# A change to a kernel

A Trainium2 kernel in Tile. Each change is traced through the code before it is run; then its result is given, and at the end why.

## The inputs

From the reference program:

~~~python
D_MODEL = 1024
BATCH = 1
SEQ = 512
DEPTH = 1
N_META = 16
D_FF = 2816
RET_HEADS = 4
RET_DK = 256
RET_DV = 512
RET_CHUNK = 128
ATT_HEADS = 8
ATT_DH = 128
IDX_HEADS = 8
IDX_DH = 64
TOPK_MAX = 256
DSA_QBLOCK = 32
ROPE_THETA = 10000.0
EPS = 1e-6
RET_QK = RET_HEADS * RET_DK
RET_V = RET_HEADS * RET_DV
ATT_W = ATT_HEADS * ATT_DH
IDX_Q = IDX_HEADS * IDX_DH
IN_SPLITS = (RET_QK, RET_QK, RET_V, RET_V, ATT_W, ATT_W, ATT_W, IDX_Q, IDX_DH, IDX_HEADS, D_MODEL, D_MODEL)
D_IN = sum(IN_SPLITS)
kernel_name = 'hybrid_retention_dsa_macaron'
_drawn_inputs = setup_inputs
def setup_inputs(seed: int = 0) -> dict:
    key = jax.random.key(seed)
    ks = jax.random.split(key, 16)
    f32 = jnp.float32
    def dense(k, fan_in, fan_out):
        return jax.random.normal(k, (DEPTH, fan_in, fan_out), f32) * fan_in ** -0.5
    def gain(k, shape):
        return 1.0 + 0.02 * jax.random.normal(k, shape, f32)
    return {
        'x': jax.random.normal(ks[0], (BATCH, SEQ, D_MODEL), f32),
        'meta_tokens': jax.random.normal(ks[1], (N_META, D_MODEL), f32),
        'ffn1_norm': gain(ks[2], (DEPTH, D_MODEL)),
        'ffn1_w_gate': dense(ks[3], D_MODEL, D_FF),
        'ffn1_w_up': dense(ks[4], D_MODEL, D_FF),
        'ffn1_w_down': dense(ks[5], D_FF, D_MODEL),
        'mix_norm': gain(ks[6], (DEPTH, D_MODEL)),
        'w_in': dense(ks[7], D_MODEL, D_IN),
        'w_ret_out': dense(ks[8], RET_V, D_MODEL),
        'w_att_out': dense(ks[9], ATT_W, D_MODEL),
        'w_mix_out': dense(ks[10], D_MODEL, D_MODEL),
        'ffn2_norm': gain(ks[11], (DEPTH, D_MODEL)),
        'ffn2_w_gate': dense(ks[12], D_MODEL, D_FF),
        'ffn2_w_up': dense(ks[13], D_MODEL, D_FF),
        'ffn2_w_down': dense(ks[14], D_FF, D_MODEL),
        'final_norm': gain(ks[15], (D_MODEL,)),
    }
def setup_inputs(seed=0):
    import zlib
    import numpy as np
    out = dict(_drawn_inputs(seed))
    spreads = {}
    factors = {'ffn1_norm': 5.001, 'mix_norm': 3.563, 'ffn2_norm': 7.467, 'final_norm': 2.86}
    for name, (base, spread) in spreads.items():
        noise = np.random.default_rng([zlib.crc32(name.encode()), seed]).standard_normal(out[name].shape)
        drawn = base * np.exp(spread * noise) if base else spread * noise
        out[name] = __import__('jax').numpy.asarray(drawn.astype(out[name].dtype))
    for name, factor in factors.items():
        out[name] = (out[name] * factor).astype(out[name].dtype)
    return out
~~~

## The kernel

This version passes the check below. Parts that the changes do not touch are left out, as marked.

~~~python
import math
from contextlib import ExitStack
import numpy as np
import concourse.bass as bass
import concourse.tile as tile
from concourse import mybir
from concourse.masks import make_identity
from concourse._compat import with_exitstack
F32 = mybir.dt.float32
F32R = mybir.dt.float32r
AF = mybir.ActivationFunctionType
ALU = mybir.AluOpType
PSUM = bass.MemoryType.PSUM
DRAM = bass.MemoryType.DRAM
P = 128
D = 1024
KD = D // P
S = 512
NM = 16
T = S + NM
# ... lines 21 to 28 left out
DV = 512
AH = 8
# ... lines 31 to 37 left out
OFF_RQ, OFF_RK, OFF_RV, OFF_RG = 0, 1024, 2048, 4096
# ... lines 39 to 68 left out
def kernel_body(ctx: ExitStack, tc: tile.TileContext, x, meta, g1, wg1, wu1, wd1, gm,
# ... lines 70 to 73 left out
    wg1, wu1, wd1, w_in = wg1[0], wu1[0], wd1[0], w_in[0]
# ... lines 75 to 77 left out
    def pool(name, bufs=1, space=None, side=None):
# ... lines 79 to 81 left out
        return tc.tile_pool(name=name, bufs=bufs, reuse_waits="tile", **kw)
    cpool = ctx.enter_context(tc.tile_pool(name="cpool", bufs=1))
    xpool = ctx.enter_context(tc.tile_pool(name="xpool", bufs=1))
    wpool = ctx.enter_context(tc.tile_pool(name="wpool", bufs=2))
    dpool = ctx.enter_context(tc.tile_pool(name="dpool", bufs=1, space=DRAM))
# ... lines 87 to 104 left out
        raw = wpool.tile([P, 2048], F32, tag="raw", name="raw", bufs=2)
# ... lines 106 to 133 left out
        def next(self):
            i = self.at
            self.at += 1
            j = i % self.step
            if j == 0:
                n = min(self.step, self.n - i) * P
                c = self.c0 + i * P
                self.raw = load_w(self.src[: self.nk * P, c : c + n], self.nk, n)
            return split_w(self.raw[:, :, j * P : (j + 1) * P])
    xs_now = {}
    def new_x(k, at=0):
# ... lines 145 to 150 left out
    REAL = slice(NM, T)
# ... lines 152 to 156 left out
    tp = {}
    def tmp():
        if tp.get("make"):
            return tp["make"]()
        return tp["pool"].tile([P, T], F32, tag="tmp", name="tmp", bufs=tp["bufs"])
# ... lines 162 to 200 left out
    R = cpool.tile([P, T], F32, name="R", tag="R", bufs=2)
    late = {}
    ssum2 = cpool.tile([P, T], F32, name="ssum2", tag="ssum2")
# ... lines 204 to 212 left out
    wx = dpool.tile([4, P, 8, S], F32, name="wx")
# ... lines 214 to 217 left out
    wrows1, wrows = (w[F0 * P : F1 * P, :].rearrange("(k two p) c -> two p k c", two=2, p=P) for w in (wd1, wd2))
    BLOCK_SUMS = ((1, 2, 1, ALU.add), (2, 0, 2, ALU.subtract), (0, 1, 0, ALU.subtract), (3, 3, 0, ALU.subtract))
    BLOCKS = ((0, C1), (1, C2), (0, C2), (1, C1))
# ... lines 221 to 233 left out
    def steps_through(steps, ahead=None):
# ... lines 235 to 268 left out
    class Sevens:
# ... lines 270 to 273 left out
        def wsum(self):
            return self.sums.tile([P, 4 * self.n], F32, tag="wsum", name="wsum", bufs=2)
# ... lines 276 to 389 left out
        def pair_steps(self, f, soon):
# ... lines 391 to 403 left out
            def take_up(i, ps, other):
# ... lines 405 to 407 left out
                tiles = u.rearrange("p (a b) t -> p a (b t)", a=2)
# ... lines 409 to 435 left out
    if True:
# ... lines 437 to 465 left out
        half = (slice(0, D // 2), slice(D // 2, D))
# ... lines 467 to 477 left out
        first_raw = [wpool.tile([P, 2048], F32, tag="raw", name="raw", bufs=2)[:, : KD * P]
                     .rearrange("p (k c) -> p k c", k=KD) for _ in range(2)]
        lo, hi = slice(0, 4), slice(4, 8)
        for cs, ks in zip(half, (lo, hi)):
# ... lines 482 to 491 left out
        def turned(h, ks):
# ... lines 493 to 528 left out
        tp.update(pool=st_pool, bufs=3)
        gap(fp, GAP1)
        sums = fp.tile([P, 5], F32, tag="sums", name="sums")
# ... lines 532 to 631 left out
        tp.update(pool=nrms.enter_context(pool("nrm", 1, side="right")), bufs=3)
        with tc.manual_schedule(engines=BUSY):
# ... lines 634 to 647 left out
            ts = s1.spare("h", "t")
# ... lines 649 to 666 left out
            ts = s1.spare("h", "t")
# ... lines 668 to 678 left out
        def down(f0, nf, taken_by, order=range(KD), load=load_w):
            raws = {}
            steps = []
            for c in order:
# ... lines 683 to 687 left out
                def run(w, lower, c=c):
                    ps = [s1.bank("psd")[:, :TH] for _ in range(2)]
                    mm3([(ps[0], one), (ps[1], two)], w, lambda k: s1.hid[f0 + k], nf)
                    lower()
                    s1.catch_up()
                    for p_, sl in zip(ps, (one, two)):
                        nc.vector.scalar_tensor_tensor(hT[c][:, sl], p_, 0.5, hT[c][:, sl], ALU.mult, ALU.add)
                    taken_by(c)
                    s1.next_sum4()
# ... lines 697 to 726 left out
        def one_row(tag):
            return cpool.tile([P, T], F32, tag=tag, name="hraw", bufs=2 if tag == "R" else 1)
        def spill1(f, u):
            k = (f - F0) // 2
            all4 = hidp.tile([P, 2, TX], F32, tag=turn(room_tags), name="ts")[:, :, :T].rearrange("p a (b t) -> p a b t", b=2)
            ts = [all4[:, i // 2, i % 2] for i in range(4)]
# ... lines 733 to 738 left out
        blocks = {}
# ... lines 740 to 750 left out
            t = hidp.tile([P, S], F32, tag="wq", name="wq")
# ... lines 752 to 779 left out
        def product1(tag, src, which, pool_of, taken, onto=None):
            steps, ws = [], []
            for j in range(4):
# ... lines 783 to 786 left out
                            wpool.tile([P, 2048], F32, tag="raw", name="raw", bufs=2)
# ... lines 788 to 801 left out
                def run(w, lower, j=j, d=d):
                    if j == 0 and onto is None:
                        streams[tag] = [unit[pool_of].tile([P, S], F32, tag="bank", name=f"ps{tag}")[:, :TH] for _ in range(4)]
                    if (tag, j) == ("Q", 0):
                        ahead[0] = 4
                    pss = streams[onto or tag]
                    h, l = (d["xp"][:, i] for i in range(2))
                    first, last = j == 0 and onto is None, j == 3
                    parts = [finish(*i) for i in FINISHED.get((tag, j), ())]
                    begun = 2 - len(parts)
                    for c in range(4):
                        for k in range(2):
                            for i, (a, m) in enumerate(((w[0], h), (w[0], l), (w[1], h))):
                                nc.tensor.matmul(pss[c], a[:, k, c * P : (c + 1) * P], m[:, k, :],
                                                 start=first and k == 0 and i == 0, stop=last and k == 1 and i == 2,
                                                 skip_group_check=onto is not None)
                        if c == 0:
                            lower()
                        if last:
                            taken(c, pss[c])
                        if c == 1:
                            s1.catch_up()
                        if 0 <= c - begun < len(parts):
                            parts[c - begun][0]()
                        if 0 <= c - 2 - begun < len(parts):
                            parts[c - 2 - begun][1]()
# ... lines 828 to 835 left out
        def begin_sums(c):
            if c == 0:
                late["R"] = cpool.tile([P, T], F32, name="R2", tag="R", bufs=2)
# ... lines 839 to 848 left out
        steps = down(0, 4, keep_sums)
# ... lines 850 to 897 left out
                nc.vector.scalar_tensor_tensor(hT[k], hT[k], gains[:, 1, k : k + 1], late["R"], ALU.mult, ALU.mult)
        bq = {(r, c): hT4[r - 1][:, :, (first, second)[c - 1]] for r in (1, 2) for c in (1, 2)}
        ts = {}
# ... lines 901 to 911 left out
        def early_step(i):
# ... lines 913 to 917 left out
            def run(w, lower):
                if i == 0:
                    enter_mixer()
                if i > 6:
                    outs, ps = halves(mm_tile("psrk"))
                elif i == 4:
                    ps = mm_tile("psik")[:, :S]
                    outs = [(ps, sl)]
                else:
                    ps = sm_tile("psiq" if i < 4 else "psrq")[:, : sl.stop - sl.start]
                    outs = [(ps, sl)]
                mm3(outs, w, xs, KD)
                early_ps[i] = ps
                lower()
                beside[i]()
# ... lines 933 to 971 left out
        def bring():
            for i, (at, width, n) in enumerate(((ret_k, 576, T), (ret_q, S, S))):
                t = hall(i, "rqk")
                at.extend(tuple(t[:, (2 * j + i) * width :][:, :n] for j in range(2)) for i in range(2))
            for i in range(2):
                nc.sync.dma_start(ret_k[i][0].bitcast(F32), fk[i])
                nc.sync.dma_start(ret_q[i][0].bitcast(F32), fs[:, 1 + i, :])
                tables.append(out_tile())
                nc.sync.dma_start(tables[i], rope[2, i])
# ... lines 981 to 1001 left out
        class Values:
# ... lines 1003 to 1012 left out
            def sums(self, n, j):
# ... lines 1014 to 1029 left out
            def leave(self, i, half, r):
                nc.gpsimd.dma_start(vst[2 * self.u + i, :, :, 2 * half : 2 * half + 2, :].rearrange("p c b d -> p c (b d)"),
# ... lines 1032 to 1036 left out
            def last_tokens(self):
                ps = sm_tile("psvl")
                for i, qs in enumerate((("11", "12"), ("21", "22"))):
# ... lines 1040 to 1052 left out
            def steps(self, nxt, beside):
# ... lines 1054 to 1056 left out
                def step(i):
                    n, name, bank_ = self.PRODUCTS[i // 2]
                    j, onto = i % 2 * 2, i // 2 in (2, 4, 5, 6)
                    def pre():
                        if i in early_sums:
                            self.sums(*early_sums[i])
                    def run(w, lower):
                        if i in (0, 6):
                            t_ = mm_tile(f"psv{bank_}")
                            d[bank_] = [t_[:, :S], t_[:, S:]]
                            d[bank_ + "w"] = t_
                        if i == 2:
                            d["Z"] = [sm_tile("psvZ") for _ in range(2)]
                        for t in range(2):
                            for k in range(2):
                                xh, xl = self.tokens(name, j + k, t)
                                for m, (a, b) in enumerate(((xh, w[0]), (xl, w[0]), (xh, w[1]))):
                                    nc.tensor.matmul(d[bank_][t], a, b[:, k, :], start=not onto and j + k + m == 0,
                                                     stop=j + k == 3 and m == 2, skip_group_check=onto)
                            if t == 0:
                                lower()
                        if i == 2:
                            self.last_tokens()
                        if i in (1, 5, 7):
                            d[i] = room("part")
                            nc.scalar.activation(self.by_columns(d[i]), self.by_tokens(d[bank_ + "w"]), AF.Copy)
                        if i == 3:
                            for t in range(2):
                                r = self.by_columns(d[1])[:, t]
                                nc.vector.tensor_tensor(r, d["Z"][t].rearrange("p (c d) -> p c d", c=4), r, ALU.add)
                            self.leave(0, 0, d[1])
                        if i == 9:
                            self.take("X", d[7])
                            self.leave(1, 1, d[7])
                        if i == 11:
                            self.take("Y", d[5])
                            self.leave(0, 1, d[5])
                        if i == 13:
                            r = room("part")
                            nc.scalar.activation(self.by_columns(r), self.by_tokens(d["Xw"]), AF.Copy)
                            self.leave(1, 0, r)
                        if i in beside:
                            beside[i]()
                        if nxt and i in after:
                            nxt.load(after[i])
                    return (pre, lambda: q[n][:, j : j + 2], run, XO)
                return [step(i) for i in range(14)]
        def gate_step(c0, i):
            raw = {}
            def pre():
                raw[0] = load_w(w_in[:, c0 : c0 + P], KD, P)
            def run(w, lower):
                ps = sm_tile("psgate")
                mm3([(ps, REAL)], w, xs, KD)
                lower()
                t = room("gate")[:, :S]
                nc.scalar.activation(t, ps, AF.Sigmoid)
                nc.gpsimd.dma_start(gd[i], t)
            return (pre, lambda: raw[0], run, 0)
# ... lines 1116 to 1121 left out
        blocks["now"] = bring_two(0) + bring_first(0)
        pool_order(wx1[3, :, 0, :], wrows1[1][:, 0, C1])
        pipe = steps_through(steps, ahead)
        with tc.manual_schedule(engines=BUSY):
# ... lines 1126 to 1151 left out
            s1.add_t(4, s1.quarter(2, 1), s1.ts[2])
            for _ in range(3):
# ... lines 1154 to 1156 left out
            for _ in range(n_busy - 8):
# ... lines 1158 to 1166 left out
            for _ in range(n_dense - n_busy - 4):
# ... lines 1168 to 1175 left out
    def rope_swap(ps, cos, sin, half, n, eng=nc.gpsimd):
        a, b = tmp(), tmp()
        av, bv = a[:, :n], b[:, :n]
        for r in range(0, P, 2 * half):
            lo, hi = slice(r, r + half), slice(r + half, r + 2 * half)
# ... lines 1181 to 1186 left out
    def index_steps():
# ... lines 1188 to 1192 left out
        for j in (3, 2, 1):
            n = P * (j + 1)
            for h0 in range(0, IH, 2):
                qh, ql = iqh[:, h0 // 2, :], iql[:, h0 // 2, :]
                qs = slice((j - 1) * P, j * P)
                pair = [sm_tile("pssc") for _ in range(2)]
                for i, (a, b) in enumerate(((qh, ikh), (qh, ikl), (ql, ikh))):
                    for ps, r in zip(pair, (0, 64)):
                        nc.tensor.matmul(ps[:, :n], a[r : r + 64, qs], b[r : r + 64, :n], start=i == 0, stop=i == 2)
                rels = [tmp() for _ in pair]
                for rel, ps in zip(rels, pair):
                    nc.scalar.activation(rel[:, :n], ps[:, :n], AF.Relu)
                for h, rel in enumerate(rels, h0):
                    nc.vector.scalar_tensor_tensor(
                        score[j], rel[:, :n], wt[:, j, h : h + 1],
                        caus[:, S - n :] if h == 0 else score[j], ALU.mult, ALU.add)
                yield
    def select_steps():
        for j in range(4):
            nc.gpsimd.memset(bias[j][:, :NM], 0.0)
        nc.gpsimd.tensor_copy(bias[0][:, NM:], caus[:, S - P :])
        for j in (3, 2, 1):
            for _ in range(TOPK // 8):
                top = bp.tile([P, 8], F32, tag="top", name="top", bufs=2)
                nc.vector.max(top, score[j])
                nc.vector.match_replace(score[j], top, score[j], MARK)
                yield
# ... lines 1220 to 1225 left out
    def tails(p, n):
        tp.update(v=stacked(p, "vtail", S), p=stacked(p, "ptail", n))
    def split_values(i, parts):
# ... lines 1229 to 1233 left out
        return [(parts[0][:, c, :], parts[1][:, c, :], tp["v"][:TR, c * P : (c + 1) * P]) for c in range(4)]
    def place_tails(i):
        for r, part in ((0, 0), (32, 0), (64, 1)):
            nc.gpsimd.dma_start(tp["v"][r : r + NM].bitcast(F32).rearrange("q (c d) -> q c d", c=4),
                                vd[i, part].rearrange("(c q) d -> q c d", q=32)[:NM])
    def split_rows(src, t, order):
        nc.scalar.activation(t[:NM], src, AF.Copy)
        at = [32 * i for i in range(1, 3) if order[i] == "h"][0]
# ... lines 1242 to 1247 stand in the diff
    def tanh_half(t, ps):
        nc.scalar.activation(t, ps, AF.Tanh, scale=0.5)
    def gate(cols, gp):
# ... lines 1251 to 1267 left out
    if True:
        TT = nc.vector.tensor_tensor
        heads = [dict(t=[], sg=[], o=[]) for _ in range(RH)]
        def bring_index():
# ... lines 1272 to 1282 left out
            for i, t in enumerate((cosi, sini)):
# ... lines 1284 to 1289 left out
            nc.sync.dma_start(caus, causal)
            for i, t in enumerate((cos, sin)):
# ... lines 1292 to 1313 left out
        def values_in(h):
# ... lines 1315 to 1319 left out
            heads[h]["vs"] = [(parts[0][:, c, :], parts[1][:, c, :], tp["v"][:TR, c * P : (c + 1) * P]) for c in range(4)]
            for low in lows:
                low()
        def rope_pieces(pa, pb, cs, sn, n, at):
# ... lines 1324 to 1328 left out
            yield
            b = new(pb, sn)
            yield
            TT(a, a, b, ALU.subtract)
            low = in_two(a, *at[0])
            yield
            a = new(pb, cs)
            yield
            b = new(pa, sn)
            yield
# ... lines 1339 to 1341 left out
            yield
            low()
            yield
        def some(steps_, n):
            for _ in range(n):
                next(steps_)
        def decayed(h):
# ... lines 1349 to 1351 left out
            for kb in range(5):
                kn = P if kb < 4 else NM
                n = S - KQ[kb]
                ps = sm_tile("psst")
                ks = slice(kb * P, kb * P + kn)
                for k in range(2):
                    for i, (a, b) in enumerate(((rk[k][0], rq[k][0]), (rk[k][0], rq[k][1]), (rk[k][1], rq[k][0]))):
                        nc.tensor.matmul(ps[:kn, :n], a[:, ks], b[:, KQ[kb] :],
                                         start=k == 0 and i == 0, stop=k == 1 and i == 2)
                t = tmp()
                u0 = UB + NM + KQ[kb] - kb * P
                TT(t[:kn, :n], ps[:kn, :n], u[:kn, u0 : u0 + n], ALU.mult)
                low()
                if kb < 4:
                    ph = rt.tile([P, wide(n)], F32R, tag=f"ph{kb}", name="ph")[:, :n]
                    pl = rt.tile([P, wide(n)], F32R, tag=f"pl{kb}", name="pl")[:, :n]
                    low = in_two(t[:, :n], ph, pl)
                    prob.append((ph, pl))
                else:
                    split_rows(t[:NM, :NM], tp["p"][:, :NM], "hlh")
            heads[h]["prob"] = prob
        def weighted(ps, vb, prob):
            for kb in range(4):
                vh, vl = (part[:, kb * P : (kb + 1) * P] for part in vb[:2])
                ph, pl = prob[kb]
                for i, (a, b) in enumerate(((vh, ph), (vh, pl), (vl, ph))):
                    nc.tensor.matmul(ps[:, KQ[kb] :], a, b, start=kb == 0 and i == 0, stop=False)
            nc.tensor.matmul(ps[:, KQ[4] :], vb[2], tp["p"][:TR, :NM], start=False, stop=True)
        def weigh(h, c):
# ... lines 1381 to 1386 left out
            if c % 2 == 0:
                d["to"] = rt.tile([P, 2, S], F32, tag="to", name="to", bufs=2)
            t = d["to"][:, c % 2, :]
# ... lines 1390 to 1399 left out
        def norm_sums(h):
# ... lines 1401 to 1405 left out
            nc.vector.tensor_scalar(ms[:, :4], col[:, :4], 1.0 / DV, EPS, ALU.mult, ALU.add)
            r = d["rcol"] = rt.tile([P, 5], F32, tag="rcol", name="rcol", bufs=2)
            nc.gpsimd.tensor_tensor(r[:, :4], ms[:, :4], mhalf[:, :4], ALU.pow)
        def norm_diag(h):
            d = heads[h]
            diag = tmp()[:, :S]
            d["diag"] = hi, lo = [tmp()[:, :S].bitcast(F32R) for _ in range(2)]
# ... lines 1413 to 1415 left out
        def norm_all(h):
            d = heads[h]
            ps = sm_tile("psn")
            for i, part in enumerate(d["diag"]):
# ... lines 1420 to 1435 left out
        def tiles(key, src, c0, n, nk=KD, width=P):
            def one(i):
                def pre():
                    if i % 2 == 0:
                        m = min(2, n - i) * width
                        raws[key, i] = load_w(src[: nk * P, c0 + i * width : c0 + i * width + m], nk, m)
                return pre, lambda: raws[key, i // 2 * 2][:, :, i % 2 * width : (i % 2 + 1) * width]
            return [one(i) for i in range(n)]
        picks = {}
        def pick(n):
            for _ in range(n):
# ... lines 1447 to 1449 left out
        def proj(name, sl, between, behind):
            def run(w, lower):
                if sl is None:
                    outs, ps = halves(mm_tile(name))
                else:
                    ps = sm_tile(name)
                    outs = [(ps, sl)]
                mm3(outs, w, xs, KD, between=between)
                lower()
                behind(ps)
            return run
        def steps_of(tiles_, runs, *how):
            return [(*t, r, 0, *how) for t, r in zip(tiles_, runs)]
        THREE = ((2, pair), (4, pair), (7, pair))
        def gates_of(h):
# ... lines 1465 to 1484 left out
            def behind_3(ps):
# ... lines 1486 to 1490 left out
                    picks["steps"] = select_steps()
                elif h == 1:
                    for _ in picks["pairs"]:
                        pass
# ... lines 1495 to 1498 left out
            sums, spread = (6, lambda: norm_sums(p)), (4, lambda: norm_all(p))
            inside = [()] * 4
            if h == 1:
                parts = [(2, lambda c=c: two_normed_parts(p, c)) for c in (0, 2)]
                inside = [((1, pair), (4, pair), sums), ((1, pair), spread, (6, pair)),
                          ((1, pair), parts[0], (4, pair), (6, pair)), ((1, pair), parts[1], (4, pair), (6, pair))]
            elif h:
                some_picks = (3, lambda: pick(1))
                inside = [(sums,), (spread,), (some_picks,), (some_picks,)]
            runs = [proj("psrg", REAL, i, b) for i, b in zip(inside, (behind_0, behind_1, behind_2, behind_3))]
            if h == 0:
                run0 = runs[0]
                def first(w, lower):
# ... lines 1512 to 1518 stand in the diff
            def q0(ps):
                pss["qa"] = ps
                if h == 1:
# ... lines 1522 to 1544 left out
            return (steps_of(tiles(("rq", h), w_in, OFF_RQ + h * DK, 2), [proj("psrq", REAL, (), q0), proj("psrq", REAL, (), q1)])
                    + steps_of(tiles(("rk", h), w_in, OFF_RK + h * DK, 2), [proj("psrk", None, (), k0), proj("psrk", None, inside, k1)]))
        def outputs(h, beside):
            def step(i):
                def run(w, lower):
                    if h == 0 and i == 0:
                        ixs.close()
                        ap = accs.enter_context(pool("acc", 1, side="right"))
                        acc_r.extend(ap.tile([P, S], F32, tag=f"accr{c}", name=f"accr{c}") for c in range(KD))
                        vr["pool"] = vrs.enter_context(pool("vraw", 1, side="right"))
                    if i == 0:
                        if h + 1 < RH:
                            new_decay(h + 1)
                            place_tails(h + 1)
                        if h + 1 < RH:
                            heads[h + 1]["raw"] = fetch_values(h + 1, vraw())
                    pss = [sm_tile("psro") for _ in range(2)]
                    rounds = [(j, 0, 4) for j in range(2)] if i else [(j, k, k + 2) for k in (0, 2) for j in range(2)]
                    for n, (j, k0, k1) in enumerate(rounds):
                        ps = pss[j]
                        mm3([(ps, slice(0, S))], [t[:, k0:k1, j * P : (j + 1) * P] for t in w],
                            lambda k: heads[h]["o"][k0 + k], k1 - k0, k0 == 0, True, k0 > 0)
                        if n == 0:
                            lower()
                            beside(i)
                        if k1 < 4:
                            continue
                        a = acc_r[2 * i + j]
                        if h == 0:
                            nc.scalar.activation(a, ps, AF.Copy)
                        else:
                            TT(a, ps, a, ALU.add)
                    if i == 3 and h + 1 < RH:
                        decayed(h + 1)
                        if h + 2 == RH:
                            attention_tables()
                        values_in(h + 1)
                return run
            how = ("dma",) if h + 1 == RH else ()
            return steps_of(tiles(("ro", h), w_ro[h * DV : (h + 1) * DV, :], 0, 4, DV // P, 2 * P),
                            [step(i) for i in range(4)], *how)
# ... lines 1586 to 1592 left out
        def attention_tables():
            for j, later in enumerate(("", "later ")):
# ... lines 1595 to 1597 left out
            for i, t in enumerate(("cos", "sin")):
# ... lines 1599 to 1616 left out
        def last_2(ps):
            first_kq.append(ps)
            low = norm_diag(p)
            pick(1)
# ... lines 1621 to 1626 stand in the diff
            n = 4 - (h == p)
            more += queries_keys(h) + gates[:n] + outputs(h - 1, beside_outputs(h - 1)) + gates[n:]
        more += steps_of(tiles("gr", w_in, OFF_GR + 2 * P, 2), [proj("psgate", REAL, (), last_0), proj("psgate", REAL, (), last_1)])
        more += steps_of(tiles("ak", w_in, OFF_AK, 1), [proj("psak", None, ((3, lambda: norm_sums(p)),), last_2)])
        more += steps_of(tiles("aq", w_in, OFF_AQ, 1), [proj("psaq", REAL, ((1, lambda: norm_all(p)), (2, lambda: two_normed_parts(p, 0)),
                                                                                  (3, lambda: two_normed_parts(p, 2))), last_3)])
        def beside_last(i):
# ... lines 1634 to 1638 left out
            if i == 2:
                for c, t in enumerate(last_gates, 2):
# ... lines 1641 to 1643 left out
        more += steps_of(tiles("gr4", w_in, OFF_GR + 4 * P, 1), [proj("psgate", REAL, (), first_kq.append)], "dma")
# ... lines 1645 to 1658 left out
        def attention_steps(kind, what, tiles_):
            def step(i, t):
                return (t[0], lambda: in_parts(t[1]()), lambda w, lower: at_step[kind](*what, i, w, lower), 0)
            return [step(i, t) for i, t in enumerate(tiles_)]
        def gate_for(kind, h):
            c = gates_left.pop(0)
            return attention_steps(kind, (h, *c), tiles(c, w_in, {"ga": OFF_GA, "gr": OFF_GR}[c[0]] + c[1] * P, 1))
        more = attention_steps("first", (), tiles(("gr", 5), w_in, OFF_GR + 5 * P, 1))
        for h in range(AH):
            if h + 1 < AH:
                for kind, c0 in (("query", OFF_AQ), ("key", OFF_AK)):
                    more += attention_steps(kind, (h,), tiles((kind, h), w_in, c0 + (h + 1) * P, 1))
                if h == 0:
                    more += gate_for("gate", h)
            else:
# ... lines 1674 to 1679 stand in the diff
        with tc.manual_schedule(engines=BUSY):
            for _ in range(4):
                next(pipe)
        dense.close()
        later.close()
        tp["make"] = None
        sel = ExitStack()
        bp = sel.enter_context(pool("bp", 1, side="right"))
        bias = [bp.tile([P, NM + P * (j + 1)], F32, tag=f"bias{j}", name=f"bias{j}") for j in range(4)]
        score = [None] + [bp.tile([P, P * (j + 1)], F32, tag=f"score{j}", name=f"score{j}") for j in range(1, 4)]
        caus = bp.tile([P, S], F32, tag="caus", name="caus")
        gap(bp, 8)
# ... lines 1692 to 1702 left out
        wt = bp.tile([P, 4, IH], F32, tag="wt", name="wt")
        rts = ExitStack()
        rt = rts.enter_context(pool("rt"))
        tp.update(pool=rt, bufs=4)
        gap(rt, 16)
        tails(rt, 64)
        ixs_at = [rt.tile([P, 2, S], F32, tag="to", name="ixs", bufs=2).rearrange("p a t -> p (a t)") for _ in range(2)]
# ... lines 1710 to 1712 left out
        ia, ib = ixs_at[0::2], ixs_at[1::2]
        ka, kb_ = tmp(), tmp()
        with tc.manual_schedule(engines=BUSY):
            while "begun" not in at_step:
# ... lines 1717 to 1743 stand in the diff
    with pool("ao") as ao:
# ... lines 1745 to 1751 stand in the diff
            scale = DH**-0.5
            TT, act = nc.vector.tensor_tensor, nc.scalar.activation
            kq, ad, pending = {"k": att["k"], "q": att["q"]}, {}, []
# ... lines 1755 to 1758 left out
            def rope_parts(ps, cs, sn, n):
                a, b = tmp()[:, :n], tmp()[:, :n]
                TT(a, ps, cs, ALU.mult)
                yield
                act(b[64:], ps[:64], AF.Copy)
                act(b[:64], ps[64:], AF.Copy)
                yield
                TT(b, b, sn, ALU.mult)
                TT(a, a, b, ALU.add)
                yield a
            def scores(q, k):
                done = []
                m = at.tile([P, 4, 4], F32, tag="stat", name="stat", bufs=2)
                for j in (2, 1, 0, 3):
# ... lines 1773 to 1780 left out
                    for i, (a, b) in enumerate(((q[0], k[0]), (q[0], k[1]), (q[1], k[0]))):
# ... lines 1782 to 1795 left out
            def turned(j, n, s, m):
                if "z" not in ad:
                    z = ad["z"] = hall(0, "turned", F32)[:, : 17 * P].rearrange("p (b j q) -> p b j q", j=4, q=32)
                    for i in range(3):
                        nc.gpsimd.memset(z[:, 4 * i + 5 : 16, i, :], 0.0)
                z = ad["z"]
# ... lines 1802 to 1806 left out
            def trip(h):
                z, d = ad["z"], pt[h % 2]
# ... lines 1809 to 1811 left out
                last = at.tile([NM, NM], F32, tag="last", name="last", bufs=2)
                nc.gpsimd.dma_start(last, z[P - NM :, 16, 3, NM:])
                ad["next"] = (d, last)
            def fetch(h):
# ... lines 1816 to 1823 stand in the diff
            def come_back(kbs):
                raws_, last = ad["trip"]
                lows = []
                for kb in kbs:
                    raw = raws_[kb]
                    j0 = max(kb - 1, 0)
                    v = raw.rearrange("p (a j q) -> p j a q", a=4, j=4)[:, j0:]
                    w = S - j0 * P
                    off = -(KQ[kb] - j0 * P) % 64
                    both = []
                    for c in "hl":
                        t = at.tile([P, wide(off + w)], F32R, tag=f"pt{c}{kb}", name=f"pt{c}")[:, off : off + w]
                        both.append(t.rearrange("p (j a q) -> p j a q", a=4, q=32))
                    lows.append(in_two(v, *both))
                    ad["parts"][kb] = [t.rearrange("p j a q -> p (j a q)")[:, KQ[kb] - j0 * P :] for t in both]
                if 3 in kbs:
                    t = tp["p"][:, :NM]
                    for at_ in (0, 64):
                        act(t[at_ : at_ + NM], last, AF.Copy)
                    lows.append(lambda: TT(t[32 : 32 + NM], last, t[:NM].bitcast(F32), ALU.subtract))
                return lows
            def weigh_v(h):
# ... lines 1846 to 1855 stand in the diff
                pending.clear()
# ... lines 1857 to 1864 stand in the diff
                    normed(*one_)
                lower()
                for one_ in done:
                    turned(*one_)
# ... lines 1869 to 1885 left out
            def values_raw(i):
                src = vst[i].rearrange("p c b d -> p c (b d)")
                parts = ad["values"] = [v[:, 4 * i - 16 : 4 * i - 12, :] for v in vo]
                nc.gpsimd.dma_start(parts[0], src)
            def values_parts(i):
                src, parts = vst[i].rearrange("p c b d -> p c (b d)"), ad["values"]
# ... lines 1892 to 1894 left out
                vs.extend((parts[0][:, c, :], parts[1][:, c, :], tp["v"][:TR, c * P : (c + 1) * P]) for c in range(4))
# ... lines 1896 to 1903 left out
            def query_step(h, i, w, lower):
                def query():
                    ps = ad["q"] = sm_tile("psaq")
                    mm3([(ps, REAL)], w, xs, KD)
                half_scores(h, lower, query)
            def key_step(h, i, w, lower):
                parts, ps = halves(mm_tile("psak"))
                ad["k"] = ps
                mm3(parts, w, xs, KD)
                rope_ = rope_parts(ad["q"], cos[:, REAL], sin[:, REAL], S)
# ... lines 1914 to 1929 left out
            def gate_step_(h, kind, c, i, w, lower):
                catch_up()
                ad["taken"] = gate_product(kind, c, w, lambda: sm_tile("psga"))
# ... lines 1933 to 1939 left out
            def weighed_gate(h, kind, c, i, w, lower):
                taken = gate_product(kind, c, w, lambda: sm_tile("psga"))
                if "taken" in ad:
                    ad.pop("taken")()
# ... lines 1944 to 1956 stand in the diff
                    taken()
                    lower()
                    low()
                    ad["later"] = [lower]
                else:
                    catch_up()
                    lower()
# ... lines 1964 to 1973 stand in the diff
                    values_parts(5)
                if h == 4:
                    place_tails(5)
            def out_step(i, w, lower):
# ... lines 1978 to 1985 left out
            at_step.update({"first": first_step, "query": query_step, "key": key_step, "gate": gate_step_,
                            "scored gate": scored_gate, "weighed gate": weighed_gate, "out": out_step})
            vs = []
            place_tails(4)
            with tc.manual_schedule(engines=BUSY):
# ... lines 1991 to 1997 stand in the diff
        mg = []
        with pool("ou") as ou:
            tp.update(pool=ou, bufs=3)
            for c in range(2):
# ... lines 2002 to 2005 left out
            for c in range(KD):
# ... lines 2007 to 2021 left out
                if c in doubled:
                    nc.scalar.activation(mh, t, AF.Copy, scale=0.5)
                    nc.vector.scalar_tensor_tensor(ml, t, 0.5, mh.bitcast(F32), ALU.mult, ALU.subtract)
# ... lines 2025 to 2035 stand in the diff
    hTok = [hpool.tile([P, D], F32, tag=f"hTok{b}", name=f"hTok{b}") for b in range(4)]
    ssum3 = hpool.tile([P, S], F32, tag="ssum3", name="ssum3")
    R3 = hpool.tile([P, S], F32, tag="R3", name="R3")
    s2 = Sevens(S, S, wg2, wu2)
    s2.sums = ctx.enter_context(pool("sums2", 1))
    with pool("om") as ou:
        tp.update(pool=ou, bufs=3)
# ... lines 2043 to 2071 left out
        ps0 = [sm_tile("psg") for _ in range(2)]
# ... lines 2073 to 2080 left out
        for _ in norm:
            pass
# ... lines 2083 to 2085 left out
    R = R3
    mixps.close()
    with pool("hid2") as hidp, ExitStack() as later:
# ... lines 2089 to 2096 left out
        ts, pr = s2.spare("h", "t"), s2.spare("l", "pr")
        with tc.manual_schedule(engines=BUSY):
            psus = [tile_of(w, "psu")]
            w = split_w(raw0[:, :, P:])
            st = [s2.gate_of(ps0[i], ts[:, i, :], R) for i in range(2)]
# ... lines 2102 to 2105 left out
            s2.normed(0, R)
# ... lines 2107 to 2111 left out
            s2.normed(1, R)
# ... lines 2113 to 2116 left out
            ts = s2.spare("h", "t")
            st = [s2.gate_of(pss[0], ts[:, 0, :], R)]
            s2.add_t(2, s2.quarter(2, 2), s2.ts[1])
# ... lines 2120 to 2124 left out
            st.append(s2.gate_of(pss[1], ts[:, 1, :], R))
# ... lines 2126 to 2128 left out
        def products(ps, b, k, w, j, first, last, onto=False):
            h, l = s2.hid[k]
            bs = slice(b * P, (b + 1) * P)
            for i, (a, m) in enumerate(((h, w[0]), (h, w[1]), (l, w[0]))):
                nc.tensor.matmul(ps, a[:, bs], m[:, j, :], start=first and i == 0, stop=last and i == 2,
                                 skip_group_check=onto)
        def down(f0, nf, n, taken_by):
            d = {}
            steps = []
            for at in range(n):
# ... lines 2139 to 2141 left out
                        d["raw"] = wpool.tile([P, 2048], F32, tag="raw", name="raw", bufs=2).rearrange("p (k c) -> p k c", k=4)
# ... lines 2143 to 2145 left out
                def run(w, lower, c=c, k0=k0):
                    if k0 == 0:
                        d["ps"] = [s2.bank("psd") for _ in range(4)]
                    for b in range(4):
                        for k in range(k0, k0 + 2):
                            products(d["ps"][b], b, f0 + k, w, k - k0, k == 0, k == nf - 1)
                        if b == 1:
                            lower()
                            s2.catch_up()
                    if k0 == nf - 2:
                        for b in range(4):
                            add_sums(b, slice(c * S, (c + 1) * S), d["ps"][b])
                            taken_by(b, c)
                    s2.next_sum4()
                steps.append((pre, lambda at=at: d[at], run))
            return steps, d
        def keep(b, c):
            pass
        fin = {}
        def square_sum(b, i, cs):
            junk = fin["p"].tile([P, 512], F32, tag="junk", name="junk", bufs=2)
            nc.scalar.activation(junk[:, : cs.stop - cs.start], hTok[b][:, cs], AF.Square,
                                 accum_out=fin["sums"][:, b, i : i + 1])
        def mean(b, i, last):
            at = fin["sums"][:, b, i : i + 1]
            nc.vector.tensor_scalar(at, at, 1.0 / D, fin["sums"][:, b, i - 1 : i] if i else EPS, ALU.mult, ALU.add)
# ... lines 2172 to 2175 left out
        def mean_square(b, i, cs):
            h, at = hTok[b][:, cs], fin["sums"]
# ... lines 2178 to 2180 left out
        def root(b, i):
            r = fin["p"].tile([P, 1], F32, tag="fr", name="fr", bufs=4)
            nc.gpsimd.tensor_tensor(r, fin["sums"][:, b, i : i + 1], mhalf[:, 0:1], ALU.pow)
# ... lines 2184 to 2187 left out
        def finish(b, i, cs, last=False):
# ... lines 2189 to 2201 left out
        def spill(f, u):
            k = (f - F0) // 2
            ts = hidp.tile([P, 2, S], F32, tag=turn(room_tags), name="ts").rearrange("p a (b t) -> p (a b) t", b=2)
            for i, (a, b) in enumerate(((u[:, 1], u[:, 0]), (u[:, 3], ts[:, 0]), (u[:, 3], u[:, 1]), (u[:, 2], ts[:, 1]))):
                nc.gpsimd.tensor_tensor(ts[:, i], a, b, ALU.subtract)
            for i, t in enumerate((u, ts)):
                nc.gpsimd.dma_start(hx[4 * i : 4 * i + 4, :, k, :].rearrange("o p t -> p o t"), t)
        s2.spill = {f: (lambda u, f=f: spill(f, u)) for f in range(F0, F1, 2)}
        def part_raw():
            i = turn(raw_tags)
            if i == 0:
                return cpool.tile([P, T], F32, tag="R", name="hraw", bufs=2)[:, :S]
            if i == 1:
                return cpool.tile([P, T], F32, tag="ssum2", name="hraw")[:, :S]
            return hpool.tile([P, S], F32, tag="ssum3", name="hraw")
        streams, ahead, behind = {}, [4], []
        def product(tag, src, which, taken, onto=None):
            steps, ws = [], []
            for j in range(4):
# ... lines 2221 to 2225 left out
                            wpool.tile([P, 2048], F32, tag="raw", name="raw", bufs=2)
# ... lines 2227 to 2239 left out
                def run(w, lower, j=j, d=d):
                    if j == 0 and onto is None:
                        streams[tag] = [s2.bank(f"ps{tag}") for _ in range(2)]
                    pss = streams[onto or tag]
                    for b in range(2):
                        half_product(pss[b], d, w, b, j == 0 and onto is None, j == 3 or (tag, b, j) == ("Q", 1, 1),
                                     onto is not None)
                        if b == 0:
                            lower()
                            s2.catch_up()
                            if behind:
                                behind.pop(0)()
                    if j == 3:
                        taken(pss)
                steps.append((pre, upper, run, d))
            return steps
        def half_product(ps, d, w, b, first, last, onto, cs=slice(0, S)):
# ... lines 2257 to 2267 left out
        def finished(half, i, cs, last=False):
# ... lines 2269 to 2283 left out
        steps = down(0, 4, 4, keep)[0]
# ... lines 2285 to 2298 left out
        with tc.manual_schedule(engines=BUSY):
# ... lines 2300 to 2330 left out
            fin["sums"] = fp.tile([P, 4, 4], F32, tag="sums", name="sums")
# ... lines 2332 to 2388 left out
~~~

## The check

Each version is built for the chip and then run in the instruction-level simulator with its race detector on. The run must end, and the outputs must be finite and agree with the reference within bounds. A version can fail by a data race, a semaphore race, a deadlock, NaN or inf, wrong values, a read of memory that it has not written, or a refusal by the build. The simulator fills memory that was never written with NaN and refuses most reads of bytes that still belong to an earlier tile. Tile gives a tile its slot at its first write; tiles of one tag take their slots in the order in which the code first writes them, while other ready work may be reordered; a deadlock over slots is found when the kernel is built. The race detector takes semaphore waits and drains, with what follows from them, as order. Queue order serves between TensorE's matmuls and transposes, except in the row-tile case below; on another engine it does not order a compute instruction's write after an earlier compute instruction's read, whatever the distance. It also counts as data races, when nothing orders them, two engines on one PSUM bank and 32-partition quadrant, reads included; two matmuls from different row tiles of one tiling mode into one bank and quadrant; and two Pool instructions in which different Q7 cores both read or both write the same 16 partitions, the cores being counted from each operand's start partition. A wait on an engine's compute instruction covers its earlier compute instructions. Most reads of SBUF or PSUM bytes last written under another tensor's name are refused, padding included.

## Change 1, to the kernel above

~~~diff
--- before.py
+++ after.py
@@ -1242,6 +1242,28 @@
         nc.scalar.activation(t[at : at + NM], src, AF.Copy)
         at = 32 * order.index("l")
         nc.vector.tensor_tensor(t[at : at + NM], src, t[:NM].bitcast(F32), ALU.subtract)
+    def block_room(tag):
+        if tag == "R":
+            return cpool.tile([P, T], F32, tag="R", name="wq", bufs=2)[:, :S]
+        if tag == "ssum2":
+            return cpool.tile([P, T], F32, tag="ssum2", name="wq")[:, :S]
+        return bp.tile([P, S], F32, tag=tag, name="wq")
+    def block_sums(n):
+        def bring(k):
+            ts = []
+            for tag, (half, cs) in zip(("R", "R", "ssum2", "caus"), BLOCKS):
+                ts.append(block_room(tag))
+                tc.keep_in_program_order(nc.sync.dma_start(ts[-1], wrows[half][:, k, cs]))
+            return ts
+        ts = bring(0)
+        yield
+        for k in range(n):
+            for i, (to, x, y, op) in enumerate(BLOCK_SUMS):
+                nc.vector.tensor_tensor(ts[to], ts[x], ts[y], op)
+                tc.keep_in_program_order(nc.sync.dma_start(wx[i, :, k, :], ts[to]))
+                if i == 3 and k + 1 < n:
+                    ts = bring(k + 1)
+                yield
     accs, vrs = ExitStack(), ExitStack()
     acc_r = []
     vr = {}
@@ -1512,7 +1534,7 @@
                     bring_index()
                     run0(w, lower)
                 runs[0] = first
-            return steps_of(tiles(("rg", h), w_in, OFF_RG + h * DV, 4), runs)
+            return steps_of(tiles(("rg", h), w_in, OFF_RG + h * DV, 4), runs, *(("dma",) if h else ()))
         def queries_keys(h):
             pss, p = {}, h - 1
             ropes = heads[h]["ropes"] = {}
@@ -1621,6 +1643,12 @@
             low()
         def last_3(ps):
             first_rope(ps, REAL, S, att["q"])()
+        block_steps = block_sums(8)
+        def with_block(step):
+            def run(w, lower):
+                step[2](w, lower)
+                next(block_steps, None)
+            return (*step[:2], run, *step[3:])
         more = gates_of(0)
         for h in range(1, RH):
             gates = gates_of(h)
@@ -1674,6 +1702,7 @@
                 more += gate_for("scored gate", h)
             more += gate_for("weighed gate", h)
         more += attention_steps("out", (), tiles("ao", w_ao, 0, 2))
+        steps[-36:] = [with_block(step) for step in steps[-36:]]
         last_step = steps[-1]
         steps[-1] = (*last_step[:2], lambda w, lower: (last_step[2](w, lower), at_step.update(begun=True)), *last_step[3:])
         steps += more
@@ -1717,27 +1746,12 @@
                 next(pipe)
             for _ in picks["steps"]:
                 pass
+            for _ in block_steps:
+                pass
         first_gate, = first_kq
         rts.close()
     vrs.close()
     ao_cols, psats = Cols(w_ao, 0, KD), []
-    def block_room(tag):
-        if tag == "R":
-            return cpool.tile([P, T], F32, tag="R", name="wq", bufs=2)[:, :S]
-        if tag == "ssum2":
-            return cpool.tile([P, T], F32, tag="ssum2", name="wq")[:, :S]
-        return bp.tile([P, S], F32, tag=tag, name="wq")
-    def bring_blocks(k):
-        ts = []
-        for tag, (half, cs) in zip(("R", "R", "ssum2", "score3"), BLOCKS):
-            ts.append(block_room(tag))
-            tc.keep_in_program_order(nc.sync.dma_start(ts[-1], wrows[half][:, k, cs]))
-        return ts
-    def block_sums(k, *ts):
-        for i, (to, x, y, op) in enumerate(BLOCK_SUMS):
-            tc.keep_in_program_order(nc.vector.tensor_tensor(ts[to], ts[x], ts[y], op))
-            nc.sync.dma_start(wx[i, :, k, :], ts[to])
-            yield
     def out_tile_ends(w, ps):
         mm3([(ps, slice(0, S))], [part[:, KD - 1 :] for part in w], lambda k: ao_parts[KD - 1], 1, False, True, True)
         return ps
@@ -1745,7 +1759,7 @@
         vo = [ao.tile([P, AH, S], F32R, tag=f"vo{i}", name="vo") for i in range(2)]
         ao_parts = [(vo[0][:, c, :], vo[1][:, c, :]) for c in range(AH)]
         with pool("at") as at:
-            tp.update(pool=at, bufs=6)
+            tp.update(pool=at, bufs=7)
             cos, sin = att["cos"], att["sin"]
             gap(at, 32)
             tails(at, 48)
@@ -1816,8 +1830,8 @@
                 d, last = ad["next"]
                 raws_ = []
                 for kb in range(4):
-                    raw = at.tile([P, S], F32, tag="turned", name="turned", bufs=3) if kb < 3 else \
-                        bp.tile([P, S], F32, tag="caus", name="turned")
+                    raw = at.tile([P, S], F32, tag="turned", name="turned", bufs=2) if kb < 2 else \
+                        bp.tile([P, S], F32, tag=("score3", "caus")[kb - 2], name="turned")
                     nc.sync.dma_start(raw, d[kb].rearrange("b k q -> (b k) q"))
                     raws_.append(raw)
                 ad["trip"], ad["parts"] = (raws_, last), [None] * 4
@@ -1846,10 +1860,6 @@
                 ps = mm_tile("psao")[:, :S]
                 weighted(ps, vs[h], ad["parts"])
                 return lambda: in_two(ps, *ao_parts[h])
-            def sums_end(h):
-                for _ in ad["sums"]:
-                    pass
-                ad["blocks"] = bring_blocks(h - 1)
             def half_scores(h, lower, beside):
                 done = scores(kq["q"], kq["k"])
                 catch = list(pending)
@@ -1857,8 +1867,6 @@
                 beside()
                 for do in ad.pop("later", ()):
                     do()
-                if h > 2:
-                    sums_end(h - 1)
                 m = done[0][3]
                 nc.vector.reciprocal(m[:, 3], m[:, 2])
                 for one_ in done:
@@ -1944,13 +1952,10 @@
                 if h > 0:
                     out_ = weigh_v(h - 1)
                     pending.insert(0, lambda: out_()())
-                sums = ad["sums"] = block_sums(h - 2, *ad["blocks"]) if h > 1 else iter(())
                 if h + 1 < AH:
                     rope_ = rope_parts(ad["k"], cos, sin, T)
                     next(rope_)
                     next(rope_)
-                    next(sums, None)
-                    next(sums, None)
                     y = next(rope_)
                     kq["k"] = att["later k"]
                     low = in_two(y, *kq["k"])
@@ -1964,10 +1969,6 @@
                     lower()
                     pending.insert(0, taken)
                 fetch(h)
-                if h == 1:
-                    ad["blocks"] = bring_blocks(0)
-                if h + 1 == AH:
-                    sums_end(h)
                 if h == 1:
                     values_raw(5)
                 if h == 2:
@@ -1991,7 +1992,6 @@
                 for _ in pipe:
                     pass
                 weigh_v(AH - 1)()()
-            blocks = ad["blocks"]
             ao_cols.next_at(2)
         mgs = ExitStack()
         mgp = mgs.enter_context(pool("mgp", 1, side="right"))
@@ -2025,11 +2025,6 @@
                 else:
                     split(t, mh, ml)
                 mg.append((mh, ml))
-                if c in (1, 4):
-                    for _ in block_sums(6 + c // 4, *blocks):
-                        pass
-                    if c == 1:
-                        blocks = bring_blocks(7)
     rtabs.close()
     f1s.close()
     hpool = ctx.enter_context(pool("hpool", 1))
~~~

### Trace

1. Hunks in order.
 - A: `block_room` and a generator `block_sums(n)` are defined before the mixer. Tags are `R`, `R`, `ssum2` in `cpool` and `caus` in `bp`. It reads `wrows` and writes the DRAM tile `wx`.
 - B: `gates_of(h)` adds `"dma"` to its step tuples for h > 0.
 - C: `block_steps = block_sums(8)` and the wrapper `with_block`.
 - D: the last 36 steps before attention are wrapped.
 - E: the generator is drained after `picks["steps"]`. The old `block_room`, `bring_blocks` and `block_sums` go.
 - F: in `at`, `tmp` bufs go from 6 to 7.
 - G: in `fetch`, tag `turned` goes from bufs 3 to 2, and kb 2 uses `bp` tag `score3`.
 - H: `sums_end`, its calls, `ad["sums"]`, `ad["blocks"]` and the loops in `ou` go.

2. Is the arithmetic of A unchanged? `BLOCK_SUMS` runs as ts1 = ts2 + ts1, ts2 = ts0 - ts2, ts0 = ts1 - ts0, ts3 = ts3 - ts0. The store after each op is of `ts[to]`. No destination is changed again within the same k: 1, 2, 0, 3 are each written once. The old code used the same table and loaded `BLOCKS` in the same order, with `score3` as the fourth home. The values in `wx[i, :, k, :]` are the same. All operands are [128, 512] F32 at partition 0, legal on VectorE, and both SBUF inputs start in one quadrant.

3. Are all eight k reached? The first `next` does bring(0) and yields. Each k then yields four times, making 33 calls. For k = 0, i = 3, the store of ts3 is issued and then bring(1). For k = 7, i = 3, `k + 1 < n` is false and nothing is brought. There are 36 wrapped steps, so calls 34 to 36 get `None` from `next(block_steps, None)`. The drain after the picks takes any remainder. The old code covered k = 0 to 5 in attention (`block_sums(h - 2)`, h = 2 to 7) and 6 and 7 in `ou`, the same eight rows.

4. Slots within A. `R` has two slots: bring(1) asks for two new tiles while the old ts0 and ts1 are live. Their last accessors are the i = 3 op (reads ts0), the i = 2 op (reads ts1) and the stores of both. All of these stand earlier in the code. `ts[3]` is stored just before bring(1). The kept sync order is store i = 3, then loads. A load waits only for earlier DVE ops and earlier stores, so no cycle forms inside the generator. The Trainium skill's DMA page says two DMAs on one queue are not ordered by the queue. For the store-then-reload on one slot, Tile's slot reuse generates a completion wait from the tile's accessors.

5. Are the first homes free? `R` and `late["R"]` serve the first FFN and the mixer norm. The last printed reader is `nc.vector.scalar_tensor_tensor(hT[k], hT[k], gains[:, 1, k : k + 1], late["R"], ...)`, before the mixer steps. `one_row` uses these tags inside the first FFN's spill and product code. `ssum2` has no printed reader in the mixer either. `part_raw` takes them again only in the second FFN, after the last store in code order.

6. `caus` is the tightest home. Its written bytes come from `nc.sync.dma_start(caus, causal)` in `bring_index`, at the first mixer step. Readers are the h == 0 operand in `index_steps` and `nc.gpsimd.tensor_copy(bias[0][:, NM:], caus[:, S - P :])`, which runs on the first `next` of `select_steps`. If bring(0) were traced before either reader, the new `caus` tile would wait for a read that follows it, which is a deadlock if that read in turn depends on work behind the load.

7. Where does bring(0) fall? Mixer steps: gates_of(0) gives 4. Each h of 1 to 3 gives 4 query and key steps, 4 gates and 4 outputs, so 36. Then come 2 `gr`, 1 `ak`, 1 `aq`, the last outputs (4, built in lines left out) and 1 `gr4`, in all 49. The last 36 start at index 13. Indices 0-3 are gates 0, 4-7 queries and keys of head 1, 8-11 gates of head 1, and 12-15 outputs of head 0. Index 13 is the second step of outputs(0), and the block call comes after its `run`.

8. Index readers: `for _ in picks["pairs"]: pass` stands in `behind_3` under `elif h == 1`, which is index 11. All `index_steps` reads of `caus` are traced before index 13. That reader closes.

9. The select reader: `picks["steps"] = select_steps()` sits in the other branch of `behind_3`, before index 11. The copy needs one `pick`. Visible picks are `some_picks` in gates of head 2 and later and in `last_2`, while `beside_outputs` is left out and runs at indices 12 and 13 through `beside(i)`. There are 48 max and replace rounds (16 per j for three j) to place in about 37 steps, so picks beside outputs(0) are plausible. The deciding line is left out, so this is a residual risk and not a finding.

10. Lines 1220 to 1225 may also read `caus` in the last part of selection. For j = 1, 128 of the 256 columns are picked. The first copy puts the diagonal mask in `bias[0]`. The printed lines show no later reader, and the lines left out cannot be settled here.

11. Is `bp` bound when `block_room("caus")` runs? `bp = sel.enter_context(...)` follows four `next(pipe)` calls of the earlier schedule and precedes the loop `while "begun" not in at_step`. `caus` is written only after it. Index 13 comes later, so the name and the pool exist.

12. The wrapper: `(*step[:2], run, *step[3:])` keeps pre, upper, the fourth field and a trailing `"dma"`. `step` is a parameter, so no late binding. `last_step = steps[-1]` is taken after wrapping, so `begun` is set after the block call. `steps += more` then adds attention steps unwrapped.

13. Hunk B: `steps_of(tiles_, runs, *how)` appends the flag exactly as outputs(3) and `gr4` do. The handler is in left-out `steps_through`. The gate tiles are [P, 8, 128] slices like `gr4`, which already takes this route with the same `tiles` shape. The flagged steps slice as `gates[:n]` without change. No illegal operand is visible.

14. Could the sync queue lock with weight loads? A kept store of block k waits for a DVE op placed after that step's `run`. Work before that op depends on loads traced earlier, and later weight loads stand behind. The waits of the block DMAs themselves point back in program order.

15. DRAM: `wx` is written earlier than before. The first FFN's spilled sums name `wx1`. `wx` readers belong to the second FFN, and Tile tracks that read after write. `wrows` is a view of the input `wd2`, written by nobody.

16. Hunk F and G space: `tmp` grows by 528 * 4 = 2112 bytes, `turned` shrinks by 512 * 4 = 2048. Growth is 64 bytes per partition in `at`. The total cannot be formed from the printed lines. The extra buffer only relaxes waits.

17. `fetch`: kb = 0, 1 take the two `turned` slots, kb = 2 takes `score3`, kb = 3 takes `caus`. `score3` is [P, 128 * 4] F32 = [P, 512], the same size as the raw. Its old readers are `select_steps`, drained by `for _ in picks["steps"]` before attention. Each tag holds exactly one head's tiles, as three `turned` slots did before, so `come_back` of head h - 1 must precede `fetch(h)` just as before. `caus` passes from the last block store to `fetch(0)`, the drain standing before `fetch(0)`. `raws_` is read under the new tile's own name after a full DMA write.

18. Hunk H: all users of `ad["sums"]`, `ad["blocks"]` and `blocks` in the diff go together. `sums_end` loses both callers. The two `next(sums, None)` calls between rope ops were filler, and `next(rope_)` still carries its own dependencies. `wx` no longer needs them.

19. Weighing: no fault is established. The riskiest new access is the early DMA into tag `caus`. Its index readers close with `for _ in picks["pairs"]`. Its selection reader depends on a pick before index 13, and a miss there could surface as a build deadlock if that read in turn stood behind the load. Next come the 64 bytes in `at`. The forecast is a pass, with deadlock as the main alternative.

Verdict before the run: it passes the check (chance of passing: 70 in 100).

### Result

The version passed the check.

## Why change 1 passed

A near version produced NaN or inf:

~~~text
NonfiniteError: wx_92 has 65536 nan elements, 50%
~~~

From that version to this one:

~~~diff
--- before.py
+++ after.py
@@ -1250,13 +1250,18 @@
         return bp.tile([P, S], F32, tag=tag, name="wq")
     def block_sums(n):
-        for k in range(n):
+        def bring(k):
             ts = []
             for tag, (half, cs) in zip(("R", "R", "ssum2", "caus"), BLOCKS):
                 ts.append(block_room(tag))
                 tc.keep_in_program_order(nc.sync.dma_start(ts[-1], wrows[half][:, k, cs]))
-            yield
+            return ts
+        ts = bring(0)
+        yield
+        for k in range(n):
             for i, (to, x, y, op) in enumerate(BLOCK_SUMS):
                 nc.vector.tensor_tensor(ts[to], ts[x], ts[y], op)
                 tc.keep_in_program_order(nc.sync.dma_start(wx[i, :, k, :], ts[to]))
+                if i == 3 and k + 1 < n:
+                    ts = bring(k + 1)
                 yield
     accs, vrs = ExitStack(), ExitStack()
@@ -1530,5 +1535,5 @@
                     run0(w, lower)
                 runs[0] = first
-            return steps_of(tiles(("rg", h), w_in, OFF_RG + h * DV, 4), runs)
+            return steps_of(tiles(("rg", h), w_in, OFF_RG + h * DV, 4), runs, *(("dma",) if h else ()))
         def queries_keys(h):
             pss, p = {}, h - 1
@@ -1741,4 +1746,6 @@
                 next(pipe)
             for _ in picks["steps"]:
+                pass
+            for _ in block_steps:
                 pass
         first_gate, = first_kq
~~~

The easiest place to break is the count of generator calls. In the near version each block needed five calls: one to load, then one after each of the four sums. Eight blocks made 40 calls, and `steps[-36:]` gives 36, with no drain. Call 36 was the load of block 7, so its four sums and stores never ran and `wx[i, :, 7, :]` stayed unwritten.

The message fits. 65536 is 128 * 512, one block row, and 50% of the data means a 131072-element read, likely a pair of rows k = 6, 7 of one `wx[i]` in the second FFN's product. The simulator fills unwritten memory with NaN; that rule comes from the check.

Here `ts = bring(0)` is followed by one `yield`, and each later load rides on the fourth sum through `if i == 3 and k + 1 < n: ts = bring(k + 1)`. That is 1 + 8 * 4 = 33 yields, within 36. `for _ in block_steps: pass` also drains any remainder before attention. Either of these two changes alone would complete row 7; neither alone was run. The third difference, the `"dma"` flag on the gate steps of heads above 0, changes neither the number of steps nor the number of generator calls. The early write into tag `caus` was accepted by build and simulator. Its index readers are drained by `for _ in picks["pairs"]`; the place of its selection reader is not fully printed.

On a chip. No chip run of this version is shown, and a pass in the simulator leaves that open.

The trace in hindsight. The forecast was right. Step 3 decided it: 33 calls against 36 steps, the last load skipped at k = 7, and the drain. The near version lacked a count that fits the steps, and it lacked the drain. Step 17 is incomplete: "Its old readers are `select_steps`" leaves out `index_steps`, which also reads `score[j]` when h is above 0; those reads are drained by `picks["pairs"]`. Step 9's "before index 11" for the `select_steps()` assignment rests on left-out lines, since the condition of that branch is not printed. Step 7's four final outputs and step 10 also rest on left-out lines. The pass settles the doubts about the `caus` reader as a build deadlock and about the 64 bytes in `at`, for this build.

To carry over. When a generator is advanced once per step of another pipeline, count its yields, loads included, against the steps that call it, and look for a drain before the data is needed.
